# Winograd-style MLP in an 8-chunk loop: ordering the VectorE PSUM sums of a chunk behind the previous chunk's down-projection gathers

A Trainium2 kernel in raw Bass, reviewed for correctness before it was run.

## The reference

~~~python
import math
import jax, jax.numpy as jnp
from jax import lax
import numpy as np
D_MODEL = 1024
BATCH = 1
SEQ = 1024
DEPTH = 1
CHUNK = 64
HEAD_DIM = 64
A_Q_HEADS = 8
A_KV_HEADS = 2
A_GROUP = A_Q_HEADS // A_KV_HEADS
WINDOW = 128
WIN_CHUNKS = WINDOW // CHUNK
KEY_SPAN = WIN_CHUNKS * CHUNK
B_HEADS = 4
B_V_DIM = 2 * HEAD_DIM
Q_BLOCK = 128
D_FF = 4 * D_MODEL
PLE_DIM = 256
NUM_BUCKETS = 32
MAX_DISTANCE = 128
N_BIAS_HEADS = A_Q_HEADS + B_HEADS
A_Q_W = A_Q_HEADS * HEAD_DIM
A_KV_W = A_KV_HEADS * HEAD_DIM
B_QK_W = B_HEADS * 2 * HEAD_DIM
B_V_W = B_HEADS * B_V_DIM
IN_W = A_Q_W + 2 * A_KV_W + 2 * B_QK_W + B_V_W
MIX_W = A_Q_W + B_V_W
EPS = 1e-6
kernel_name = "hybrid_swa_sink_diffattn_block"
def rmsnorm(x, g):
    xf = x.astype(jnp.float32)
    y = xf * lax.rsqrt(jnp.mean(xf * xf, axis=-1, keepdims=True) + EPS)
    return (y * g.astype(jnp.float32)).astype(x.dtype)
def t5_bucket(rel):
    nb = NUM_BUCKETS // 2
    ret = (rel > 0).astype(jnp.int32) * nb
    n = jnp.abs(rel)
    max_exact = nb // 2
    nf = jnp.maximum(n, 1).astype(jnp.float32)
    large = max_exact + (jnp.log(nf / max_exact) / math.log(MAX_DISTANCE / max_exact)
                         * (nb - max_exact)).astype(jnp.int32)
    large = jnp.minimum(large, nb - 1)
    return ret + jnp.where(n < max_exact, n, large)
def swa_sink_attention(q, k, v, sinks, rel_bias):
    B, S = q.shape[0], q.shape[1]
    nc = S // CHUNK
    qc = q.reshape(B, nc, CHUNK, A_KV_HEADS, A_GROUP, HEAD_DIM)
    kc = k.reshape(B, nc, CHUNK, A_KV_HEADS, HEAD_DIM)
    vc = v.reshape(B, nc, CHUNK, A_KV_HEADS, HEAD_DIM)
    pad = ((0, 0), (WIN_CHUNKS - 1, 0), (0, 0), (0, 0), (0, 0))
    kp, vp = jnp.pad(kc, pad), jnp.pad(vc, pad)
    kb = jnp.concatenate([kp[:, j:j + nc] for j in range(WIN_CHUNKS)], axis=2)
    vb = jnp.concatenate([vp[:, j:j + nc] for j in range(WIN_CHUNKS)], axis=2)
    s = jnp.einsum('bcqhgd,bckhd->bchgqk', qc, kb).astype(jnp.float32) / math.sqrt(HEAD_DIM)
    qi = jnp.arange(CHUNK, dtype=jnp.int32)
    kj = jnp.arange(KEY_SPAN, dtype=jnp.int32)
    rel = kj[None, :] - (WIN_CHUNKS - 1) * CHUNK - qi[:, None]
    bias = rel_bias[t5_bucket(rel)][..., :A_Q_HEADS].astype(jnp.float32)
    bias = bias.transpose(2, 0, 1).reshape(A_KV_HEADS, A_GROUP, CHUNK, KEY_SPAN)
    s = s + bias[None, None]
    cidx = jnp.arange(nc, dtype=jnp.int32)
    valid = (cidx[:, None] - (WIN_CHUNKS - 1) + kj[None, :] // CHUNK) >= 0
    s = jnp.where(valid[None, :, None, None, None, :], s, -jnp.inf)
    sk = sinks.astype(jnp.float32).reshape(1, 1, A_KV_HEADS, A_GROUP, 1, 1)
    m = jnp.maximum(jnp.max(s, axis=-1, keepdims=True), sk)
    e = jnp.exp(s - m)
    w = e / (jnp.sum(e, axis=-1, keepdims=True) + jnp.exp(sk - m))
    o = jnp.einsum('bchgqk,bckhd->bcqhgd', w.astype(v.dtype), vb)
    return o.reshape(B, S, A_Q_W)
def diff_attention(q, k, v, lam, lam_init, subln_g, rel_bias):
    B, S = q.shape[0], q.shape[1]
    nqb = S // Q_BLOCK
    qblocks = q.reshape(B, nqb, Q_BLOCK, B_HEADS, 2, HEAD_DIM).transpose(1, 0, 2, 3, 4, 5)
    kpos = jnp.arange(S, dtype=jnp.int32)
    def one_block(args):
        qb, bi = args
        qpos = bi * Q_BLOCK + jnp.arange(Q_BLOCK, dtype=jnp.int32)
        s = jnp.einsum('bqhtd,bkhtd->bhtqk', qb, k).astype(jnp.float32) / math.sqrt(HEAD_DIM)
        rel = kpos[None, :] - qpos[:, None]
        bias = rel_bias[t5_bucket(rel)][..., A_Q_HEADS:].astype(jnp.float32).transpose(2, 0, 1)
        s = s + bias[None, :, None]
        mask = (kpos[None, :] // CHUNK) <= (qpos[:, None] // CHUNK)
        s = jnp.where(mask[None, None, None], s, -jnp.inf)
        pr = jax.nn.softmax(s, axis=-1)
        a = pr[:, :, 0] - lam * pr[:, :, 1]
        o = jnp.einsum('bhqk,bkhe->bqhe', a.astype(v.dtype), v)
        o = rmsnorm(o, subln_g) * (1.0 - lam_init)
        return o.astype(v.dtype)
    out = lax.map(one_block, (qblocks, jnp.arange(nqb, dtype=jnp.int32)))
    return out.transpose(1, 0, 2, 3, 4).reshape(B, S, B_V_W)
def setup_inputs(seed: int = 0) -> dict:
    key = jax.random.key(seed)
    ks = jax.random.split(key, 20)
    f32 = jnp.float32
    nrm = lambda k, shape, s: jax.random.normal(k, shape, f32) * s
    gain = lambda k, shape: 1.0 + 0.05 * jax.random.normal(k, shape, f32)
    return {
        "x": nrm(ks[0], (BATCH, SEQ, D_MODEL), 1.0),
        "p": nrm(ks[1], (DEPTH, BATCH, SEQ, PLE_DIM), 1.0),
        "attn_norm_g": gain(ks[2], (DEPTH, D_MODEL)),
        "w_in": nrm(ks[3], (DEPTH, D_MODEL, IN_W), D_MODEL ** -0.5),
        "rel_bias": nrm(ks[4], (NUM_BUCKETS, N_BIAS_HEADS), 0.5),
        "sinks": nrm(ks[5], (DEPTH, A_Q_HEADS), 1.0),
        "lam_q1": nrm(ks[6], (DEPTH, HEAD_DIM), 0.1),
        "lam_k1": nrm(ks[7], (DEPTH, HEAD_DIM), 0.1),
        "lam_q2": nrm(ks[8], (DEPTH, HEAD_DIM), 0.1),
        "lam_k2": nrm(ks[9], (DEPTH, HEAD_DIM), 0.1),
        "subln_g": gain(ks[10], (DEPTH, B_V_DIM)),
        "w_out": nrm(ks[11], (DEPTH, MIX_W, D_MODEL), MIX_W ** -0.5),
        "mlp_norm_g": gain(ks[12], (DEPTH, D_MODEL)),
        "w_up": nrm(ks[13], (DEPTH, D_MODEL, D_FF), D_MODEL ** -0.5),
        "w_down": nrm(ks[14], (DEPTH, D_FF, D_MODEL), D_FF ** -0.5),
        "ple_norm_g": gain(ks[15], (DEPTH, D_MODEL)),
        "w_ple_gate": nrm(ks[16], (DEPTH, D_MODEL, D_MODEL), D_MODEL ** -0.5),
        "w_ple_proj": nrm(ks[17], (DEPTH, PLE_DIM, D_MODEL), PLE_DIM ** -0.5),
        "final_norm_g": gain(ks[18], (D_MODEL,)),
    }
def reference(x, p, attn_norm_g, w_in, rel_bias, sinks, lam_q1, lam_k1, lam_q2, lam_k2,
              subln_g, w_out, mlp_norm_g, w_up, w_down, ple_norm_g, w_ple_gate, w_ple_proj,
              final_norm_g):
    B, S = x.shape[0], x.shape[1]
    h = x
    splits = np.cumsum([A_Q_W, A_KV_W, A_KV_W, B_QK_W, B_QK_W]).tolist()
    for i in range(DEPTH):
        u = rmsnorm(h, attn_norm_g[i])
        proj = u @ w_in[i]
        qa, ka, va, qb, kb, vb = jnp.split(proj, splits, axis=-1)
        oa = swa_sink_attention(qa.reshape(B, S, A_Q_HEADS, HEAD_DIM),
                                ka.reshape(B, S, A_KV_HEADS, HEAD_DIM),
                                va.reshape(B, S, A_KV_HEADS, HEAD_DIM),
                                sinks[i], rel_bias)
        lam_init = 0.8 - 0.6 * math.exp(-0.3 * i)
        lam = (jnp.exp(jnp.sum(lam_q1[i].astype(jnp.float32) * lam_k1[i].astype(jnp.float32)))
               - jnp.exp(jnp.sum(lam_q2[i].astype(jnp.float32) * lam_k2[i].astype(jnp.float32)))
               + lam_init)
        ob = diff_attention(qb.reshape(B, S, B_HEADS, 2, HEAD_DIM),
                            kb.reshape(B, S, B_HEADS, 2, HEAD_DIM),
                            vb.reshape(B, S, B_HEADS, B_V_DIM),
                            lam, lam_init, subln_g[i], rel_bias)
        h = h + jnp.concatenate([oa, ob], axis=-1) @ w_out[i]
        z = rmsnorm(h, mlp_norm_g[i]) @ w_up[i]
        h = h + jnp.square(jax.nn.relu(z)) @ w_down[i]
        gate = jax.nn.sigmoid(rmsnorm(h, ple_norm_g[i]) @ w_ple_gate[i])
        h = h + gate * (p[i] @ w_ple_proj[i])
    return rmsnorm(h, final_norm_g)
_drawn_inputs = setup_inputs
def setup_inputs(seed=0):
    import zlib
    import numpy as np
    out = dict(_drawn_inputs(seed))
    spreads = {}
    factors = {'sinks': 8.0, 'lam_q1': 104.816, 'lam_k2': 101.248, 'ple_norm_g': 23.09, 'lam_k1': 2.943}
    for name, (base, spread) in spreads.items():
        noise = np.random.default_rng([zlib.crc32(name.encode()), seed]).standard_normal(out[name].shape)
        drawn = base * np.exp(spread * noise) if base else spread * noise
        out[name] = __import__('jax').numpy.asarray(drawn.astype(out[name].dtype))
    for name, factor in factors.items():
        out[name] = (out[name] * factor).astype(out[name].dtype)
    return out
~~~

## The kernel before

This version failed with a data race:

~~~text
RaceCondition: Single-core race (core 0)
WRITE(ps) without proper synchronization with prior op READ(ps) which is DVE instruction #545, but this WRITE is only synchronized with DVE instructions through #544.
Prior Instruction I-9996 : DVE TensorTensor wait:S[p_done]>=21 out=[dt.float32@h_83_set+2048:[[8192, 128], [1, 512]]] in=[dt.float32@ps_set+2048:[[4096, 128], [1, 512]], dt.float32@h_83_set+2048:[[8192, 128], [1, 512]]] op=AluOpType.add  update:S[dn_free]++1
Current Instruction I-10004 : DVE TensorTensor wait:S[up_third]>=2 out=[dt.float32@ps_set+2048:[[4096, 128], [1, 1024]]] in=[dt.float32@ps_set+3072:[[4096, 128], [1, 1024]], dt.float32@block_raw6_81_set:[[1024, 128], [1, 1024]]] op=AluOpType.subtract  update:S[up_sum]++1
~~~

Parts that the change does not touch are left out, as marked.

~~~python
from contextlib import ExitStack
import numpy as np
import concourse.bass as bass
from concourse import mybir
ALU = mybir.AluOpType
ACT = mybir.ActivationFunctionType
F32 = mybir.dt.float32
F32R = mybir.dt.float32r
AX_X = mybir.AxisListType.X
P = 128
T = 1024
D = 1024
DT = D // P
TT = T // P
HALF = T // 2
HD = 64
A_HEADS, B_HEADS = 8, 4
CHUNKS = 8
PLE = 256
EPS = 1e-6
NEG = -1e30
LAM_INIT = 0.8 - 0.6 * 1.0
NBUCKET = 32
LINE = 384
N_UNIT = TT * B_HEADS
N_SLOT = 2 * TT
QA_BLOCK = {0: 14, 1: 20}
KA_BLOCK = {0: 12, 1: 18}
VA_BLOCK = {0: 13, 1: 19}
# ... lines 30 to 32 left out
LAST_STAGE = 2 * CHUNKS - 1
GATE0 = MLP0 + 7 * LAST_STAGE + 4
DONE0 = MLP0 - 2
ORDER = (0, 7, 1, 6, 2, 5, 3, 4)
B11, T1, T2, B22, T3, T4, B21 = range(7)
UP = (B11, T1, T2, B21, T3, B22, T4)
STREAMED = (B11, T1, B21, B22, T4)
OUT_ORDER = (0, 4, 1, 5, 2, 6, 3, 7)
Y_DVE, Y_ACT = (2, 4, 6), (0, 1, 3, 5, 7)
# ... lines 42 to 57 left out
JOBS = [("Q0", 0, 6), ("Q0", 1, 7), ("VT0", 0, 6), ("VT0", 1, 7), ("V1", 0, 6), ("V1", 1, 7)]
# ... lines 59 to 62 left out
JOB_DONE = {(name, half): n + 1 for n, (name, half, _) in enumerate(JOBS)}
JOB_BANK = {(name, half): b for name, half, b in JOBS}
JOB_TURN = {(name, half): [j for j in JOBS if j[2] == b].index((name, half, b)) for name, half, b in JOBS}
# ... lines 66 to 95 left out
def build(nc, x, p, attn_norm_g, w_in, rel_bias, sinks, lam_q1, lam_k1, lam_q2, lam_k2, subln_g, w_out,
          mlp_norm_g, w_up, w_down, ple_norm_g, w_gate, w_ple, final_norm_g, onehot, out):
    ctx = ExitStack()
    with ctx:
# ... lines 100 to 106 left out
        def sem(name):
            return ctx.enter_context(nc.semaphore(name))
        KB_ = 1024
# ... lines 110 to 191 left out
        ps = ctx.enter_context(nc.psum_tensor("ps", [P, 8 * 512], F32))
# ... lines 193 to 212 left out
        h_save = nc.dram_tensor("h_save", [P, DT * T], F32).ap()
        lo_save = [nc.dram_tensor(f"lo_save{n}", [P, 2 * T], F32).ap() for n in range(len(STREAMED))]
        line_once = nc.dram_tensor("line_once", [12, LINE], F32).ap()
        line_rows = nc.dram_tensor("line_rows", [12 * P * LINE], F32).ap()
# ... lines 217 to 260 left out
        op_hi, op_lo = sem("op_hi"), sem("op_lo")
        p_done, dn_free = sem("p_done"), sem("dn_free")
        raw_x_full = [sem("raw_x_full0"), sem("raw_x_full1")]
        up_copied, up_third, up_sum = sem("up_copied"), sem("up_third"), sem("up_sum")
# ... lines 265 to 327 left out
        RAW = {B11: 0, T3: 1, B22: 2, B21: 3, T1: 4, T2: 5, T4: 6}
        B12_RAW, B11_LO = 1, 7
        LAST = 7 * (CHUNKS - 1)
# ... lines 331 to 722 left out
        def _(act):
# ... lines 724 to 937 left out
            def copy_first(c):
                a, b, _, _ = pairs_of(c)
                act.wait_ge(blk_done, up_product(c, 0) + 1 - DONE0)
                if c:
                    act.wait_ge(dn_free, 32 * (c - 1) + 30)
                    nc.scalar.copy(bank(2 * b, 2), bank(2 * a, 2)).then_inc(up_copied, 1)
                else:
# ... lines 945 to 1054 left out
        def _(pe):
# ... lines 1056 to 1280 left out
            BEHIND = (4, 5, 6, 7, 0, 1, 2, 3)
# ... lines 1282 to 1350 left out
            def up_products(c, n, tiles=range(2)):
# ... lines 1352 to 1357 left out
                if n < 2 and c:
                    pe.wait_ge(dn_free, 32 * (c - 1) + (26, 28)[n])
                if n in (2, 3):
                    pe.wait_ge(up_copied, c + 1)
# ... lines 1362 to 1372 left out
            def products(c, n):
# ... lines 1374 to 1378 left out
                for i in range(4):
                    if n < 2 and i in (0, 2):
                        pe.wait_ge(z_sq, 4 * c + (1, 3, 2, 4)[2 * n + i // 2])
                    elif n in (2, 3, 4, 5):
                        pe.wait_ge(dn_free, 32 * c + 4 * (n - 2) + i + 1)
                    elif n == 6:
                        pe.wait_ge(dn_free, 32 * c + 16 + 2 * i + 2)
                    for kk in range(2):
                        mm = step(down_bank(c, n, i), kk * HALF + i * P, b % 2, xh[:, half_of(kk)], xl[:, half_of(kk)],
# ... lines 1388 to 1501 left out
        def _(dve):
# ... lines 1503 to 1630 left out
                b = JOB_BANK[f"O{j}", half]
                hj = h[:, j * T + half * HALF:j * T + (half + 1) * HALF]
                dve.wait_ge(job_done, done(f"O{j}", half))
                nc.vector.tensor_tensor(hj, bank(b), hj, ALU.add).then_inc(job_free[b], 1)
            def step_b(hh, k):
                u = TT * hh + k
                if u < N_UNIT - 1:
                    soft_b(u + 1, 0)
                    soft_b(u + 1, 1)
                else:
                    soft_a(0)
                if k == 0:
                    if hh < 3:
                        take(f"V{hh + 1}", 1, v_raw)
                    else:
                        take("AV", 0, v_raw)
                if k == 4:
                    if hh < 3:
                        take(f"Q{hh + 1}", 0, q_b[(hh + 1) % 2], HD ** -0.5)
                    else:
                        take("AQ2", 0, aq[2], HD ** -0.5)
                if k == 5 and hh in (1, 2):
                    take_o(hh - 1, 0)
                if k == 5 and hh == 3:
                    take_o(2, 1)
                if k == 6 and hh in (1, 2):
                    take_o(hh - 1, 1)
                if u < N_UNIT - 1:
                    mix_b(u + 1)
                else:
                    sum_a(0)
                if hh < 3:
                    if k == 1:
                        take(f"K{hh + 1}", 0, k_b[(hh + 1) % 2])
                    if k == 2:
                        take(f"K{hh + 1}", 1, k_b[(hh + 1) % 2])
                    if k == 5:
                        take(f"Q{hh + 1}", 1, q_b[(hh + 1) % 2], HD ** -0.5)
                    if k == 6 and hh < 2:
                        take(f"V{hh + 2}", 0, v_raw)
                    if k == 6 and hh == 2:
                        take("AK", 0, ak)
                else:
                    if k == 1:
                        take("AQ0", 0, aq[0], HD ** -0.5)
                    if k == 2:
                        take("AQ1", 0, aq[1], HD ** -0.5)
                    if k == 3:
                        take_o(2, 0)
                    if k == 5:
                        take("AQ3", 0, aq[3], HD ** -0.5)
                    if k == 6:
                        take("AK", 1, ak)
                if hh and k == 1:
                    head_mean(hh - 1)
                if hh and k == 2:
                    head_norm(hh - 1)
            def step_a(v):
                if v == 0:
                    soft_a(1)
                if v < N_SLOT - 2:
                    soft_a(v + 2)
                if v == 0:
                    sum_a(1)
                    take("AV", 1, v_raw)
                    head_mean(3)
                if v == 1:
                    take("AQ0", 1, aq[0], HD ** -0.5)
                if v == 2:
                    head_norm(3)
                if v == 3:
                    take("AQ1", 1, aq[1], HD ** -0.5)
                if v == 4:
                    take_o(3, 0)
                    take("AQ2", 1, aq[2], HD ** -0.5)
                if v == 6:
                    take("AQ3", 1, aq[3], HD ** -0.5)
                if v == 8:
                    dve.wait_ge(h_back, 32)
                if 8 <= v <= 12:
                    take_out(v - 8, 0)
                lo_a(v)
                if v < N_SLOT - 2:
                    sum_a(v + 2)
                if v == 5:
                    take_o(3, 1)
                if v in (13, 14):
                    take_out(v - 8, 0)
            dve.wait_ge(h_saved, 16)
            dve.wait_ge(ln_rows, 16)
            dve.wait_ge(bias_b_in, B_HEADS * 16)
            dve.wait_ge(bias_ok, 1)
            soft_b(0, 0)
            soft_b(0, 1)
            take("V1", 0, v_raw)
            dve.wait_ge(vch, 4)
            mix_b(0)
            for hh in range(B_HEADS):
                for k in range(TT):
                    if (hh, k) == (3, 7):
                        dve.wait_ge(bias_ok, 3)
                    step_b(hh, k)
            for v in range(N_SLOT):
                step_a(v)
            def residual(e):
                hj = h[:, e * T:(e + 1) * T]
                if e % 2:
                    dve.wait_ge(blk_done, product(CHUNKS - 1, e // 2) + 1 - DONE0)
                else:
                    dve.wait_ge(p_done, 21 * (CHUNKS - 1) + e // 2 + 1)
                nc.vector.tensor_tensor(hj, bank(2 * (e % 4), 2), hj, ALU.add).then_inc(ps_free, 1)
            def gained_lo(j, g0, n):
                dve.wait_ge(act_hi, n + 1)
                nc.vector.scalar_tensor_tensor(out=z_lo[:, bass.ds(j * T, T)], in0=h[:, bass.ds(j * T, T)],
                                               scalar=g_col[:, bass.ds(g0 + j, 1)],
                                               in1=z_hi[:, bass.ds(j * T, T)].bitcast(F32), op0=ALU.mult,
                                               op1=ALU.subtract).then_inc(act_ok, 1)
            def token_norm(n, bank_):
                dve.wait_ge(stat, n - 1)
                mean_square(n, ps[:, bank_ * 512:bank_ * 512 + TT])
                diagonals(n)
                dve.wait_ge(rstd_ok, n)
            def gained_rest(x, i, j, half, out_at, hi_ok, n, out_ok):
                o = up_hi_at(x) + i * HALF
                dve.wait_ge(hi_ok, n)
                nc.vector.scalar_tensor_tensor(out=up_lo[:, out_at:out_at + HALF],
                                               in0=h[:, j * T + half * HALF:j * T + (half + 1) * HALF],
                                               scalar=g_col[:, 8 + j:9 + j], in1=up_hi[:, o:o + HALF].bitcast(F32),
                                               op0=ALU.mult, op1=ALU.subtract).then_inc(out_ok, 1)
            def token_sums(i):
                t1, t2, t3 = (raw[i][:, :] for raw in t_raw)
                g0, g4 = g_col[:, 8 + i:9 + i], g_col[:, 12 + i:13 + i]
                h0 = h[:, i * T:i * T + HALF]
                h40, h41 = h[:, (i + 4) * T:(i + 4) * T + HALF], h[:, (i + 4) * T + HALF:(i + 5) * T]
                dve.wait_ge(b12_ok, i + 1)
                b12 = b12_raw[i % 2][:, :]
                nc.vector.scalar_tensor_tensor(out=t1, in0=h0, scalar=g0, in1=b12, op0=ALU.mult,
                                               op1=ALU.subtract).then_inc(sums_raw, 1)
                nc.vector.scalar_tensor_tensor(out=t3, in0=h41, scalar=g4, in1=b12, op0=ALU.mult,
                                               op1=ALU.subtract).then_inc(sums_raw, 1)
                dve.wait_ge(sums_raw, 4 * i + 1)
                nc.vector.scalar_tensor_tensor(out=t2, in0=h41, scalar=g4, in1=t1, op0=ALU.mult,
                                               op1=ALU.add).then_inc(sums_raw, 1)
                dve.wait_ge(sums_raw, 4 * i + 3)
                nc.vector.scalar_tensor_tensor(out=t4_raw[i][:, :], in0=h40, scalar=g4, in1=t2,
                                               op0=ALU.mult, op1=ALU.subtract).then_inc(sums_raw, 1)
            def sums_rest(i):
                dve.wait_ge(sums_raw, 4 * i + 4)
                for n, (x, raw) in enumerate(zip((T1, T2, T3), t_raw)):
                    o, to = up_hi_at(x) + i * HALF, (n + 1) * 2 * T + i * HALF
                    dve.wait_ge(sums_hi, 4 * i + n + 1)
                    nc.vector.tensor_tensor(up_lo[:, to:to + HALF], raw[i][:, :], up_hi[:, o:o + HALF].bitcast(F32),
                                            ALU.subtract).then_inc(t_lo, 1)
                o = up_hi_at(T4) + i * HALF
                dve.wait_ge(sums_hi, 4 * i + 4)
                nc.vector.tensor_tensor(t4_lo[:, i * HALF:(i + 1) * HALF], t4_raw[i][:, :],
                                        up_hi[:, o:o + HALF].bitcast(F32), ALU.subtract).then_inc(t_lo, 1)
            def sum_s1(g):
                x = a22_slot(g)
                dve.wait_ge(raw_full[1], raw_count(g))
                dve.wait_ge(raw_x_full[x], 32 * (g + 1))
                if g:
                    dve.wait_ge(lo_done, stage_block(g - 1, 5 if g % 2 else 3) + 1)
                nc.vector.tensor_tensor(s_sum[:, :], w_raw[:, D:2 * D], raw_x[x][:, :], ALU.add).then_inc(s_dve, 1)
            def sum_s3(g):
                dve.wait_ge(s_pool, 2 * g + 1)
                dve.wait_ge(s_dve, 2 * g + 1)
                nc.vector.tensor_tensor(w_raw[:, D:2 * D], raw_x[a22_slot(g)][:, :], w_raw[:, 0:D],
                                        ALU.subtract).then_inc(s_dve, 1)
            take_out(DT - 1, 0)
            for i in range(4):
                gained_rest(B11, i, i, 0, i * HALF, b11_hi, i + 1, b11_lo)
            dve.wait_ge(h_back2, 32)
            for n, j in enumerate(OUT_ORDER):
                if n == DT - 1:
                    sum_s1(0)
                take_out(j, 1)
                if n % 2:
                    wait_taken(dve, f"O{j}", 1)
                    token_sums(j - 4)
                    sums_rest(j - 4)
            def gained_lo(j, g0, n):
                dve.wait_ge(act_hi, n + 1)
                nc.vector.scalar_tensor_tensor(out=z_lo[:, bass.ds(j * T, T)], in0=h[:, bass.ds(j * T, T)],
                                               scalar=g_col[:, bass.ds(g0 + j, 1)],
                                               in1=z_hi[:, bass.ds(j * T, T)].bitcast(F32), op0=ALU.mult,
                                               op1=ALU.subtract).then_inc(act_ok, 1)
            def first_blocks():
                dve.wait_ge(blk_done, up_product(0, 0) + 1 - DONE0)
                dve.wait_ge(lo_saved[0], 16)
                for i in range(4):
                    gained_rest(B21, i, i + 4, 0, i * HALF, b21_hi, i + 1, b21_lo)
                dve.wait_ge(blk_done, up_product(0, 1) + 1 - DONE0)
                dve.wait_ge(lo_saved[1], 16)
                for i in range(4):
                    gained_rest(B22, i, i + 4, 1, 2 * T + i * HALF, b22_hi, i + 1, b22_lo)
            def plus_third(c, to, n):
                a, b, third, d = pairs_of(c)
                dve.wait_ge(blk_done, up_product(c, n) + 1 - DONE0)
                dve.wait_ge(up_third, c + 1)
                nc.vector.tensor_tensor(bank(2 * to, 2), bank(2 * b, 2), block_raw[RAW[T4]][:, :], ALU.subtract
                                        ).then_inc(up_sum, 1)
            def hidden(c, m, pair, half, raw):
                n = 4 * c + m
                z = bank(2 * pair, 2).rearrange("p (i t) -> p i t", t=HALF)
                to = raw[:, :].rearrange("p (i t) -> p i t", t=HALF)
                r = rstd[:, half_of(half)].unsqueeze(1).to_broadcast([P, 2, HALF])
                nc.vector.scalar_tensor_tensor(out=to, in0=z, scalar=0.0, in1=r, op0=ALU.max,
                                               op1=ALU.mult).then_inc(z_pos, 1)
                dve.wait_ge(z_pos, n + 1)
                nc.vector.scalar_tensor_tensor(out=to, in0=z, scalar=0.0, in1=to, op0=ALU.max,
                                               op1=ALU.mult).then_inc(z_sq, 1)
            def rest(count, lo, raw, hi):
                dve.wait_ge(op_hi, count)
                nc.vector.tensor_tensor(block_lo[lo][:, :], block_raw[raw][:, :], hi[:, :].bitcast(F32),
                                        ALU.subtract).then_inc(op_lo, 1)
            def rest_of(c, n):
                x = RAW[(B11, T1, T2, B22, T3, T4, B21)[n]]
                rest(7 * c + n + 1, B11_LO if n == 0 else x, x, block_hi[n % 3])
            def block_sum(to, low, high, op=ALU.subtract):
                nc.vector.tensor_tensor(block_raw[to][:, :], block_raw[low][:, :], block_raw[high][:, :],
                                        op).then_inc(t_ok, 1)
            def gather(c, n):
                d0 = 32 * c + 4 * n if n < 5 else 32 * c + 4 * n + 4
                for i in range(4):
                    if i < 3:
                        dve.wait_ge(p_done, 21 * c + 3 * n + i + 1)
                    else:
                        dve.wait_ge(blk_done, product(c, n) + 1 - DONE0)
                    if n == 3:
                        dve.wait_ge(dn_free, 32 * c + 8 + i + 1)
                    if n == 5:
                        dve.wait_ge(dn_free, 32 * c + 16 + 2 * i + 1)
                    o = down_bank(c, n, i)
                    low, high = h[:, i * T:(i + 1) * T], h[:, (i + 4) * T:(i + 5) * T]
                    if n in (0, 6):
                        to = [low[:, half_of(0)]]
                    elif n in (2, 3):
                        to = [low[:, half_of(1)]]
                    elif n == 1:
                        to = [high[:, half_of(1)]]
                    elif n == 5:
                        to = [high[:, half_of(0)]]
                    else:
                        to = [high[:, half_of(0)], high[:, half_of(1)]]
                    for hq in to:
                        nc.vector.tensor_tensor(hq, o, hq, ALU.add).then_inc(dn_free, 1)
            r11, r12, r22, r21 = (block_raw[n] for n in (RAW[B11], B12_RAW, RAW[B22], RAW[B21]))
            for c in range(CHUNKS):
                a, b, third, d = pairs_of(c)
                g = 2 * c
                last = c == CHUNKS - 1
                sum_s3(g)
                if c == 0:
                    first_blocks()
                    token_norm(2, 5)
                plus_third(c, d, 2)
                dve.wait_ge(blk_done, up_product(c, 3) + 1 - DONE0)
                hidden(c, 0, a, 0, r11)
                if not last:
                    sum_s1(g + 1)
                rest_of(c, 0)
                dve.wait_ge(up_sum, 2 * c + 1)
                plus_third(c, third, 4)
                dve.wait_ge(up_sum, 2 * c + 2)
                hidden(c, 1, third, 1, r22)
                if last:
                    dve.wait_ge(z_sq, 4 * c + 2)
                    rest(LAST + 2, RAW[B22], RAW[B22], block_hi[1])
                dve.wait_ge(blk_done, up_product(c, 5) + 1 - DONE0)
                hidden(c, 2, d, 1, r12)
                dve.wait_ge(z_sq, 4 * c + 3)
                if last:
                    rest(LAST + 3, B12_RAW, B12_RAW, block_hi[2])
                else:
                    block_sum(RAW[T1], B12_RAW, RAW[B11])
                    dve.wait_ge(t_ok, 4 * c + 1)
                    block_sum(RAW[T2], RAW[B22], RAW[T1])
                dve.wait_ge(blk_done, up_product(c, 6) + 1 - DONE0)
                hidden(c, 3, b, 0, r21)
                dve.wait_ge(z_sq, 4 * c + 4)
                if last:
                    rest(LAST + 4, RAW[B21], RAW[B21], block_lo[RAW[T1]])
                    break
                dve.wait_ge(t_ok, 4 * c + 2)
                rest_of(c, 1)
                block_sum(RAW[T4], RAW[B21], RAW[T2])
                dve.wait_ge(t_ok, 4 * c + 3)
                rest_of(c, 2)
                gather(c, 0)
                block_sum(RAW[T3], RAW[B22], B12_RAW)
                dve.wait_ge(t_ok, 4 * c + 4)
                rest_of(c, 3)
                sum_s3(g + 1)
                gather(c, 1)
                rest_of(c, 4)
                gather(c, 2)
                rest_of(c, 5)
                gather(c, 3)
                rest_of(c, 6)
                gather(c, 4)
                sum_s1(g + 2)
                gather(c, 5)
                gather(c, 6)
            for e in range(DT):
                residual(e)
                gained_lo(e, 16, e)
            token_norm(3, 6)
            for k in range(2):
                dve.wait_ge(ple_hi_ok, k + 1)
                nc.vector.tensor_tensor(ple_lo[:, k * T:(k + 1) * T], bank(4 + 2 * k, 2),
                                        ple_hi[:, k * T:(k + 1) * T].bitcast(F32), ALU.subtract).then_inc(ple_lo_ok, 1)
            def gate(j, s):
                tj = temp[s][:, :]
                hj = h[:, bass.ds(j * T, T)]
                dve.wait_ge(blk_done, GATE0 - DONE0 + j + 1)
                nc.vector.tensor_tensor(tj, bank(2 * s, 2), rstd[:, :], ALU.mult).then_inc(gt_r, 1)
                dve.wait_ge(gt_s, j + 1)
                dve.wait_ge(ple_done, j + 1)
                nc.vector.tensor_tensor(tj, bank(4 + 2 * s, 2), tj, ALU.mult).then_inc(gt_m, 1)
                dve.wait_ge(gt_m, j + 1)
                nc.vector.tensor_tensor(hj, hj, tj, ALU.add).then_inc(ps_free, 1)
            for j in range(DT - 2):
                gate(j, j % 2)
            gate(DT - 2, 0)
            def last_gate(r):
                c = slice(r * HALF, (r + 1) * HALF)
                dve.wait_ge(half_mm, r + 1)
                nc.vector.tensor_tensor(temp[1][:, half_of(r)], bank(2 + r), rstd[:, c],
                                        ALU.mult).then_inc(gt_r, 1)
            def last_residual(r):
                tj = temp[1][:, half_of(r)]
                hj = h[:, (DT - 1) * T + r * HALF:(DT - 1) * T + (r + 1) * HALF]
                dve.wait_ge(gt_s, DT + r)
                dve.wait_ge(ple_done, DT)
                nc.vector.tensor_tensor(tj, bank(6 + r), tj, ALU.mult).then_inc(gt_m, 1)
                dve.wait_ge(gt_m, DT + r)
                nc.vector.tensor_tensor(hj, hj, tj, ALU.add).then_inc(h_last, 1)
                dve.wait_ge(sq_ok, 3 * (DT + 1) + DT - 1)
                dve.wait_ge(h_last, r + 1)
                nc.vector.tensor_tensor(sqt[:, r * HALF:(r + 1) * HALF], hj, hj, ALU.mult).then_inc(sq_last, 1)
            def last_mean(r):
                c = slice(4 * r, 4 * r + 4)
                dve.wait_ge(stat, 4 + r)
                nc.vector.scalar_tensor_tensor(out=mean[:, c], in0=ps[:, 6 * 512 + TT + 4 * r:6 * 512 + TT + 4 * r + 4],
                                               scalar=1.0 / D, in1=mean_b[:, c], op0=ALU.mult,
                                               op1=ALU.add).then_inc(mean_ok, 1)
            def scaled_out(t):
                dve.wait_ge(pow_ok, 4 + t // 4)
                dve.wait_ge(y_tr, t + 1)
                nc.vector.tensor_scalar(y_out[:, t * D:(t + 1) * D], y_banks(t), rs8[:, t:t + 1], None,
                                        ALU.mult).then_inc(y_dve, 1)
            last_gate(0)
            last_residual(0)
            dve.wait_ge(stat, 3)
            nc.vector.tensor_scalar(mean_b[:, :], ps[:, 6 * 512:6 * 512 + TT], 1.0 / D, EPS, ALU.mult,
                                    ALU.add).then_inc(part_ok, 1)
            dve.wait_ge(part_ok, 1)
            last_gate(1)
            last_mean(0)
            last_residual(1)
            scaled_out(Y_DVE[0])
            last_mean(1)
            for t in Y_DVE[1:]:
                scaled_out(t)
INPUTS = ["x", "p", "attn_norm_g", "w_in", "rel_bias", "sinks", "lam_q1", "lam_k1", "lam_q2", "lam_k2", "subln_g",
          "w_out", "mlp_norm_g", "w_up", "w_down", "ple_norm_g", "w_ple_gate", "w_ple_proj", "final_norm_g"]
def kernel(**inputs):
    import concourse.bacc as bacc
    from concourse.bass_utils import run_bass_kernel_spmd
    nc = bacc.Bacc("TRN2", target_bir_lowering=False, num_devices=1)
    arrays, args = {}, []
    def give(name, a):
        arrays[name] = a
        args.append(nc.dram_tensor(name, a.shape, mybir.dt.from_np(a.dtype), kind="ExternalInput").ap())
    for name in INPUTS:
        a = np.ascontiguousarray(inputs[name])
        if name in ("w_in", "w_out", "w_up", "w_down", "w_ple_gate", "w_ple_proj"):
            a = a[0]
        give(f"in_{name}", a)
    give("t5_onehot", t5_onehot())
    args.append(nc.dram_tensor("out_0", (1, T, D), F32, kind="ExternalOutput").ap())
    build(nc, *args)
    r = run_bass_kernel_spmd(nc, [arrays], core_ids=[0])
    return r.results[0]["out_0"]
~~~

## The change

The MLP runs in eight chunks. Each chunk forms its up-projection with seven block products in four PSUM bank pairs, and VectorE builds two of the combined blocks straight into PSUM by subtracting a saved product from the running sum. The change makes `plus_third` wait, from the second chunk on, until all 32 `dn_free` increments of each earlier chunk's gathers have arrived. The pair it overwrites is then known to have been read out before the new sum lands in it.

~~~diff
--- before.py
+++ after.py
@@ -1827,8 +1827,10 @@
             def plus_third(c, to, n):
                 a, b, third, d = pairs_of(c)
                 dve.wait_ge(blk_done, up_product(c, n) + 1 - DONE0)
                 dve.wait_ge(up_third, c + 1)
+                if c:
+                    dve.wait_ge(dn_free, 32 * c)
                 nc.vector.tensor_tensor(bank(2 * to, 2), bank(2 * b, 2), block_raw[RAW[T4]][:, :], ALU.subtract
                                         ).then_inc(up_sum, 1)
             def hidden(c, m, pair, half, raw):
                 n = 4 * c + m
~~~

## The check

The check is the build for the chip, then a run in the instruction-level simulator with its race detector on. The run must end, and the outputs must be finite and agree with the reference within bounds. The ways it can end:

A. it passes
B. a data race: two accesses to the same memory (SBUF, PSUM or DRAM) that nothing orders, a PSUM bank conflict among them
C. a semaphore race: a wait that different increments can meet, or an increment or clear that is not ordered with a wait and can change what the wait sees
D. deadlock or hang: instructions wait on each other for ever, whether the build finds the cycle, the simulator stops, or the run times out
E. NaN or inf turns up in an output or on the way
F. wrong values: finite, but they differ from the reference by more than the check allows
G. a read of memory that was never written or still holds another tile's data, or an access out of bounds
H. the build refuses the kernel: no space, an operand or instruction that the hardware rules do not allow, or a check of the builder such as low-precision accumulation
I. the chip stops the program with an error

## The review, before the run

**The reported pair.** The earlier read waits for `p_done>=21`. In `gather` that is 21·0 + 3·6 + 2 + 1, so it is `gather(0, 6)` with i=2, reading bank 4 (`ps+2048`). The write is `plus_third(1, d, 2)` into banks 4 and 5, so d is pair 2. DVE was known only through #544 because the chain ran through ACT's `act.wait_ge(dn_free, 32 * (c - 1) + 30)`. The 30th increment is `gather(0, 6)` i=1, which leaves i=2 and i=3 uncovered. Both lie in pair d.

**Count of the new wait.** `gather` increments `dn_free` once per target. Calls n=0..3 give 16, n=4 gives 8 (two targets per i), and n=5 and n=6 give 4 each, for 32 per chunk. `32 * c` is therefore met exactly by i=3 of `gather(c-1, 6)`. The next increment comes from `gather(c, 0)`, later in the same queue, so nothing else can meet the wait. The PE offsets 26 and 28, ACT's 30 and the within-chunk waits fit the same count.

**Deadlock.** All 32·c increments belong to DVE instructions earlier in program order. The wait only lets the pipeline finish and needs nothing new from PE or ACT. Chunk 0 skips it. The largest value waited for here is 224.

**The other pairs.** The `z_sq` order in `products` puts even down products in pairs a and d, and odd ones in third and b.
- Next a comes from `gather` 5 i=0,1 (26), and next third from `gather` 5 i=2,3 (28).
- Next b comes from `gather` 6 i=0,1 (30).
- d comes from `gather` 6 i=2,3 (now 32).

Every pair has its wait, and the rotation of a, third and b keeps the pattern over later chunks.

**Second `plus_third(c, third, 4)`.** It overwrites third after `up_third`, so ACT has already saved the product. The old gather reads lie behind the same DVE wait. Its source b is guarded by `blk_done` for product 4.

**`block_raw[RAW[T4]]`.** ACT rewrites it each chunk. The last DVE read, `rest_of(c, 5)`, comes before `gather(c, 3)`, hence before ACT's wait for 30. The DVE `block_sum` into it follows `dve.wait_ge(up_sum, 2 * c + 2)`. Safe.

**Other DVE reuse across chunks.** A wait on the last gather covers all earlier DVE instructions, so raw and lo blocks rewritten in the next chunk are ordered too. This helps chunk 7, which takes the `last` path.

**Algebra.** `token_sums` makes T1 = B11−B12, so product 1 has the opposite sign and subtracting it is right. The targets of `d`, `third`, `b` and `a` match the four Winograd outputs, and the gather targets are consistent.

**Least trusted: written-bits of d.** VectorE writes do not set has_written (the PSUM page of the Trainium skill), so product 5 adds onto the DVE sum only where a matmul left the bits set. For c≥1 the previous down product wrote full 512-column banks. For c=0, `token_norm(2, 5)` takes its statistics in bank 5, inside d. A start there clears the bank's bits and sets only a few columns. A later rstd broadcast over the full pair would set them again, but that code is not shown. If it does not, the result is wrong values rather than a race.

Also unseen are PE's waits on `up_sum` and the last chunk's PE path. Chunk 0 already passed the detector with the former, and the change leaves both alone. The race had hidden any fault in later chunks or in the final comparison.

Chances: A 0.73, B 0.10, C 0.02, D 0.03, E 0.01, F 0.08, G 0.01, H 0.01, I 0.01.

Forecast: A

## The result

The version passed the check. It also gave the right result on a Trainium2 chip.

## Why

The earlier run decides the central point. It reported the DVE read that waits for `p_done>=21` against the next chunk's sum in `plus_third`. In `gather` the wait is `21 * c + 3 * n + i + 1`, and 21 is c=0, n=6, i=2. The read starts at `ps_set+2048`, bank 4. The write starts there too and covers 1024 columns, banks 4 and 5. With `up_third>=2` it belongs to c=1.

DVE was known only through #544. ACT's `act.wait_ge(dn_free, 32 * (c - 1) + 30)` fits that: the 30th increment is `gather(0, 6)` i=1, just before #545. `sum_s3(2)` stands between the two accesses, but its wait on `s_dve` reaches only back to `sum_s1(2)`, issued before `gather(0, 5)`. Being in one DVE queue did not count as order.

The new line is `dve.wait_ge(dn_free, 32 * c)`. One chunk gives 4 increments from each of `gather` 0, 1, 2, 3, 5 and 6, and 8 from `gather` 4, which has two targets per i. That makes 32, so the value is reached only when i=3 of `gather(c - 1, 6)` has completed. Both banks of pair d have then been read.

No deadlock arises. Every awaited increment comes from a DVE instruction earlier in the same program order. Chunk 7 waits for 224, exactly 7 times 32, and it leaves the loop at `break` before any gather of its own.

The other pairs were already covered. The z_sq waits in `products` place a and d under even products, and third and b under odd ones. Old third and old b are released by `gather` 5 (26 and 28), and old a by `gather` 6 i=0,1 (30). Only old d, released by the last two increments, lay behind a wait that stopped at 30. The second call, `plus_third(c, third, 4)`, meets a wait that the first has already satisfied.

The arithmetic is untouched: the change adds no instruction that writes data. The sum is still pair b minus the saved product in `block_raw[RAW[T4]]`. The final comparison passed, so no fault in later chunks moved the outputs beyond the check's bounds.

Small slips show how tight the count is. A wait of `32 * (c - 1) + 31` would cover bank 4 and leave the bank 5 read of i=3 open (not run). A wait of `32 * (c + 1)` would stand ahead of the gathers that must supply the count; they come later in DVE's own queue, so DVE would wait for ever (not run).

Some things remain unsettled. The lines for `pairs_of`, `down_bank`, the writer behind `up_third`, and PE's wait before it adds onto the sum in d are left out. The review's worry about written-bits of d at c=0, after `token_norm(2, 5)` has used bank 5, is answered by the correct result in the simulator and on the chip, but not by a printed line.

## On a chip

The PSUM page of the Trainium skill says that the written-bits are all set in a fresh process and otherwise stay as the previous kernel on that core left them. Here the kernel also gave the right result on a Trainium2 chip; whether every possible starting state was met is not shown.

## The review in hindsight

The review was right. The deciding step was "Calls n=0..3 give 16, n=4 gives 8 (two targets per i), and n=5 and n=6 give 4 each, for 32 per chunk", joined to placing the reported read at i=2 of `gather(0, 6)`. That showed the old bound of 30 to be two short and the new bound exact. Looking through the other three pairs then showed that no second gap of the same kind remained.

Some statements go beyond the printed code. The rotation of the pairs is one, since `pairs_of` is left out. Another is "ACT rewrites it each chunk", about `block_raw[RAW[T4]]`. The instruction that increments `up_third` is among the lines left out, so its engine is an inference. The 0.08 on wrong values for the c=0 written-bits was a fair reserve, since the shown lines could not close it.

## What to carry to other kernels

When a buffer passes from one loop trip to the next, count the release semaphore up to the last reader of that exact buffer, and check that the writer's own wait, or one it inherits, reaches this count. The earlier run shows that the race detector asks for such a wait even between two VectorE instructions in one queue, and that the wait inherited through another engine did not reach past the count that engine had waited for. When adding a wait on an engine's own increments, confirm that all of them stand earlier in its program order.
